# A change to a kernel

A Trainium2 kernel in raw Bass. Each change is traced through the code before it is run; then its result is given, and at the end why.

## The inputs

From the reference program:

~~~python
D_MODEL = 1024
BATCH = 1
SEQ = 512
DEPTH = 1
GRID_W = 64
N_Q_HEADS = 16
N_KV_HEADS = 4
HEAD_DIM = 64
ROPE_THETA = 10000.0
Q_BLOCK = 128
SSD_EXPAND = 2
D_INNER = SSD_EXPAND * D_MODEL
SSD_HEAD_DIM = 64
N_SSD_HEADS = D_INNER // SSD_HEAD_DIM
N_SSD_GROUPS = 4
D_STATE = 128
D_CONV = 5
CHUNK = 128
D_FF = 4 * D_MODEL
EPS = 1e-6
ATTN_Q_DIM = N_Q_HEADS * HEAD_DIM
ATTN_KV_DIM = N_KV_HEADS * HEAD_DIM
CONV_DIM = D_INNER + 2 * N_SSD_GROUPS * D_STATE
D_IN_PROJ = ATTN_Q_DIM + 2 * ATTN_KV_DIM + CONV_DIM + D_INNER + 2 * N_SSD_HEADS + 2 * D_MODEL
DEPTH_2 = 2
N_A = max(1, DEPTH_2 // 2)
N_B = DEPTH_2 - N_A
D_RNN = 1280
RNN_BLOCKS = 10
RNN_BW = D_RNN // RNN_BLOCKS
CONV_WIDTH = 4
LRU_C = 8.0
N_HEADS = 8
QK_NOPE = 128
QK_ROPE = 64
V_DIM = 128
KV_RANK = 256
Q_RANK = 384
ATTN_SCALE = (QK_NOPE + QK_ROPE) ** -0.5
_drawn_inputs = setup_inputs
def setup_inputs(seed=0):
    out = dict(first_inputs(seed))
    for name, value in second_inputs(seed + 1).items():
        if name != "x":
            out[name + "_2"] = value
    return out
def setup_inputs(seed=0):
    import zlib
    import numpy as np
    out = dict(_drawn_inputs(seed))
    spreads = {}
    factors = {'norm1_w': 8.0,
     'norm2_w': 5.822,
     'q_norm_w': 8.0,
     'k_norm_w': 8.0,
     'conv_b': 8.0,
     'ssd_D': 8.0,
     'ssd_norm_w': 8.0,
     'norm_a_2': 4.027,
     'b_rg_2': 8.0,
     'b_ig_2': 8.0,
     'norm_kv_2': 8.0,
     'kv_norm_2': 8.0,
     'norm_b_2': 8.0,
     'q_norm_2': 8.0,
     'final_norm_2': 2.839}
    for name, (base, spread) in spreads.items():
        noise = np.random.default_rng([zlib.crc32(name.encode()), seed]).standard_normal(out[name].shape)
        drawn = base * np.exp(spread * noise) if base else spread * noise
        out[name] = __import__('jax').numpy.asarray(drawn.astype(out[name].dtype))
    for name, factor in factors.items():
        out[name] = (out[name] * factor).astype(out[name].dtype)
    return out
~~~

## The kernel

This version passes the check below. Parts that the changes do not touch are left out, as marked.

~~~python
from contextlib import ExitStack
import concourse.bass as bass
from concourse import mybir
F32 = mybir.dt.float32
F32R = mybir.dt.float32r
BF16 = mybir.dt.bfloat16
ALU = mybir.AluOpType
ACT = mybir.ActivationFunctionType
AX = mybir.AxisListType.X
P = 128
D_MODEL, SEQ = 1024, 512
N_Q, N_KV, HD = 16, 4, 64
# ... lines 13 to 15 left out
N_HEADS, QK_NOPE, QK_ROPE, V_DIM, KV_RANK, Q_RANK = 8, 128, 64, 128, 256, 384
# ... lines 17 to 21 left out
NCH = SEQ // P
# ... lines 23 to 223 left out
        self.eng, self.sem, self.n = eng, sem, 0
# ... lines 225 to 229 left out
def build(nc, d):
    with ExitStack() as ctx:
# ... lines 232 to 234 left out
        def sem(name):
            return ctx.enter_context(nc.semaphore(name))
# ... lines 237 to 259 left out
        identb, mask_kq, mask_qk = (cstb[:, i * P:(i + 1) * P] for i in range(3))
# ... lines 261 to 269 left out
        with Arena():
# ... lines 271 to 274 left out
            with Arena():
                csB = sb("cs_rows", [P, 4, SEQ])
                Ex = sb("C_decayed", [P, 4, SEQ])
                Dm = sb("M", [P, 4, SEQ])
# ... lines 279 to 314 left out
            root_v = [sb(f"root{b}", [P, SEQ]) for b in range(2)]
            sil = [sb(f"gate_silu{b}", [P, SEQ]) for b in range(2)]
            yF = sb("y_full", [P, SEQ])
        with Arena():
            rope2 = (rs_ssd, rstd)
            turned_q = std
            ckH, ckL = sb("ckv_hi", [P, CKT, SEQ], F32R), sb("ckv_lo", [P, CKT, SEQ], F32R)
            cqH, cqL = sb("cq_hi", [P, CQT, SEQ], F32R), sb("cq_lo", [P, CQT, SEQ], F32R)
            krHL, krH = sb("krope_hi_over_lo", [P, SEQ], F32R), sb("krope_hi", [QK_ROPE + 1, SEQ], F32R)
            qrHH = [sb(f"qrope_hi_twice{b}", [P, SEQ], F32R) for b in range(2)]
            qrL = [sb(f"qrope_lo{b}", [QK_ROPE + 1, SEQ], F32R) for b in range(2)]
            knH, knL, qnH, qnL = ([sb(f"{n}{b}", [P, SEQ], F32R) for b in range(2)]
                                  for n in ("knope_hi", "knope_lo", "qnope_hi", "qnope_lo"))
            vm = sb("v_tok", [P, NCH, VHEADS, V_DIM])
            rstd_kv, gate_x3, den_sum = (sb(n, [P, SEQ]) for n in ("rstd_kv", "gate_third", "prob_sum"))
            G = [t[4], t[5], gate_x3]
            PT2 = sb("probs2", [P, NCH, SEQ])
            ckf = PT2[:, 0:CQT, :]
        bank = [ctx.enter_context(nc.psum_tensor(f"bank{i}", [P, SEQ], F32)) for i in range(8)]
        PST = CB = bank[2]
        XT, STF, STB, YP = bank[3:7]
        M, S, OP, DEN = bank[3:5], bank[5:7], bank[7], bank[4]
        ADA = bank[7]
        SCALE_ROWS, SCALE_TURNED = bank[3], bank[7]
        SHIFT_ROWS, SHIFT_TURNED = bank[4:6], (bank[6], bank[7])
        scale_rows = std[:, 0:ROW_W]
        shift_rows = [std[:, (q + 2) % 4 * P:((q + 2) % 4 + 1) * P] for q in range(N_PARTS)]
        shift_turned = [SHIFT_TURNED[q % 2][:, (2 * (q % 2) + q // 2) * P:(2 * (q % 2) + q // 2 + 1) * P] for q in range(N_PARTS)]
        ROW, OQ, OT = bank[0], (bank[7], bank[1]), bank[2]
        zth = [t[4][:, :], t[5][:, :]]
        sums_row = std
        t_yz = [xsF[0][:, :], xsF[1][:, :]]
        s_in, s_rates, tap_done, s_x, s_rope, s_x2, s_out = sem("inputs_in"), sem("rates_in"), sem("conv_first_tap"), [sem(f"x_in{b}") for b in range(2)], sem("rope_in"), sem("x_again"), sem("out_done")
        w_in = [sem(f"slab_in{b}") for b in range(RAW_RING)]
        hi_done, lo_done = sem("slab_hi"), sem("slab_lo")
        gemm_done = sem("tile_done")
        evac = [sem(f"tile_evacuated{b}") for b in range(8)]
        v_step, a_step = sem("vector_step"), sem("scalar_step")
        vec_prep = sem("vector_prep")
        ada_in, ada2_in = ([sem(f"{n}{b}") for b in range(w)] for n, w in (("ada_in", KT), ("ada2_in", 2)))
        ada_acc, ada_red, mod_ready = sem("ada_added"), sem("ada_reduced"), sem("mod_ready")
        c_th, c_ready = sem("silu_c"), sem("silu_c_ready")
        mod_sum, mod_kept, mod_turned, mod1_ready = (sem(n) for n in ("mod_rows", "mod_rows_kept", "mod1_turned", "mod1_ready"))
        n1_added = sem("n1_squares_added")
        sq_ready, stat_mm, std_ready, rstd_ready = sem("square"), sem("square_summed"), sem("std"), sem("rstd")
        rows_ready, rows_kept, qk_std, qk_inv = sem("rstd_rows"), sem("rstd_rows_kept"), sem("qk_std"), sem("qk_rstd")
        sq_added = sem("squares_added")
        nfull = sem("normed")
        hiA, hiB, hiC, hiY, hiK, hiX = (sem(f"hi_{n}") for n in "ABCYKX")
        rdyA, rdyB, rdyC, rdyY, rdyK, rdyX = (sem(f"ready_{n}") for n in "ABCYKX")
        dt_turned = sem("dt_turned")
        sp_x, sp_e = sem("softplus_arg"), sem("softplus_exp")
        a_ready, cs_done, cs_ev, tot_e, cs_sb, cs_dram = (sem(n) for n in ("dt_a", "cs_psum", "cs_tok", "decay_arg",
                                                                           "cs_rows_sb", "cs_rows_dram"))
        wdec, decb = sem("decay_state"), sem("decay_chunk")
        dt_floor, ln_ready, lncs_ready, raw_exp, exp_masked, x_kept = (sem(n) for n in (
            "dt_floor", "log_dt", "log_dt_minus_cs", "exponents", "exponents_masked", "x_by_token"))
        csb_in, e_ready, ed_ready = sem("cs_in"), sem("C_decay"), sem("M_exp")
        conv_th, conv_done, z_th = sem("conv_tanh"), sem("conv_done"), sem("z_tanh")
        xt_done, xs_sc, bt_done, bt_ev, cb_done = (sem(n) for n in ("x_turned", "x_scaled", "B_turned", "B_tok",
                                                                           "CB_psum"))
        m_ready, ce_ready, st_done, rec_done = sem("M_ready"), sem("CE_ready"), sem("states_psum"), sem("states_run")
        y_done, yz_ready = sem("y_psum"), sem("y_gated")
        k_ready, q_ready, fills = sem("k_ready"), sem("q_ready"), sem("fills")
        swapped, rot_step, rope_done = sem("halves_swapped"), sem("rotation_product"), sem("roped")
        turned = sem("pair_turned")
        qk_done, exp_done, pv_done, o_ev = sem("scores"), sem("probs"), sem("pv"), sem("attn_out")
        mx_done, mx_red, rows_done, row_ready = sem("max_scores"), sem("max_taken"), sem("max_row"), sem("max_row_in_q")
        mrg = sem("merged")
        lam_e, lam_l = sem("lam_exp"), sem("lam_ln")
        c20, rg_th, ig_th, t2_done, xbi_done, s_done, xbs_done = (sem(n) for n in (
            "conv2_first", "rg_tanh", "ig_tanh", "tanh_half", "gated_x", "sqrt_done", "gated_x_scaled"))
        xb_scaled, gt_scaled = sem("xb_scaled"), sem("gt_scaled")
        p_ready, a_exp, am1_done, a_full = (sem(n) for n in ("decay_variance", "decay", "decay_minus_one", "decay_full"))
        g_th = sem("gate_tanh")
        ck_x = sem("c_normed")
        kr_ready, kn_hi, qr_ready, qn_hi, gh_th = (sem(n) for n in (
            "krope", "kn_hi", "qrope", "qn_hi", "gate2_tanh"))
        qk2, exp2, pv2, o2, mxd2, mxr2, rows2, row2, yb = (sem(n) for n in (
            "scores2", "probs2", "pv2", "attn2_out", "max2_scores", "max2_taken", "max2_row", "max2_row_in_q", "attn2_gated"))
        fin_ready = sem("final_ready")
        lat_scaled, gh_scaled = sem("latent_scaled"), sem("gate2_scaled")
        den_added, den_done = sem("probs_added"), sem("denominator")
        rope2_in = sem("rope2_in")
        def wait_tile(eng, name):
            eng.wait_ge(gemm_done, TILES[name][0] + 1)
        def wait_evac(eng, name):
            b, used = BANK_OF[name]
            eng.wait_ge(evac[b], used + 1)
        def gb(name):
            return bank[BANK_OF[name][0]]
        def inc_evac(ins, name):
            ins.then_inc(evac[BANK_OF[name][0]], 1)
        def by_token(norm):
            return roots[:, NCH * ROOT_AT[norm]:NCH * (ROOT_AT[norm] + 1)]
        def r32(ap):
            return ap.bitcast(F32)
        block = ctx.enter_context(nc.Block())
        @block.sync
        def _(sp):
            for n, dst in (("prm", prm), ("cst", cst), ("cstb", cstb)):
                sp.dma_start(dst[:, :], d[n]).then_inc(s_in, 16)
            for half in range(2):
                k = slice(half * KT // 2, (half + 1) * KT // 2)
                sp.dma_start(xF[:, k, :], d["x"][:, k, :]).then_inc(s_x[half], 16)
            for p in range(KT):
                sp.dma_start(piece[p][:, :, :], d["ada"][p].rearrange("p (k n) -> p k n", k=2)).then_inc(ada_in[p], 16)
                if p == KT // 2:
                    sp.dma_start(raw[0][:, :], d["ws"][0]).then_inc(w_in[0], 16)
            for s in range(1, RAW_RING):
                sp.dma_start(raw[s][:, :], d["ws"][s]).then_inc(w_in[s], 16)
            sp.dma_start(tbc[:, :], d["tb"].partition_broadcast(P)).then_inc(s_rates, 16)
            whole = (N_SLABS - RAW_RING + 1) // RAW_RING * RAW_RING
            with sp.Fori(RAW_RING, whole, RAW_RING) as s0:
                for b in range(RAW_RING):
                    sp.wait_ge(lo_done, s0 + (b - RAW_RING + 1))
                    sp.dma_start(raw[b][:, :], d["ws"][bass.ds(s0 + b, 1)].rearrange("o p n -> (o p) n"))\
                        .then_inc(w_in[b], 16)
            for s in range(whole, N_SLABS):
                sp.wait_ge(lo_done, s - RAW_RING + 1)
                sp.dma_start(raw[s % RAW_RING][:, :], d["ws"][s]).then_inc(w_in[s % RAW_RING], 16)
            for m in range(KT):
                sp.wait_ge(fin_ready, m + 1)
                sp.dma_start(d["out"][m], xF[:, m, :]).then_inc(s_out, 16)
            sp.wait_ge(s_out, 16 * KT)
        @block.gpsimd
        def _(pool):
            def fill_attention():
                parts = [(vv[:, :, :, HD:HD + 1], 1.0)]
                parts += [(r32(kH[g][HD:HD + 1, :]), 1.0) for g in range(N_KV)]
                for n, (part, value) in enumerate(parts):
                    nc.gpsimd.memset(part, value).then_inc(fills, 1)
                    pool.wait_ge(fills, n + 1)
            def add_square(norm, k):
                n, step = STAT_AT[norm][0] + k, POOL_AT[norm] + k - 1
                pool.wait_ge(sq_ready, n + 1)
                if k == 1:
                    at = list(POOLED).index(norm)
                    pool.wait_ge(stat_mm, SUM_AT[list(POOLED)[at - 1] if at else "n1"])
                    first = sq[(n - 1) % 2]
                else:
                    pool.wait_ge(sq_added, step)
                    first = sq_sum
                nc.gpsimd.tensor_tensor(sq_sum[:, :], first[:, :], sq[n % 2][:, :], ALU.add).then_inc(sq_added, 1)
            squares = {}
            for i in range(1, PAIRS - 1):
                squares.setdefault(slab_of((between(i + 1) or [("so", N_GROUPS - 1, 0)])[0]) + (AHEAD + 1 if i + 1 in LATE_ROUND else 4), []).append(("ssd", i))
            for norm, kind in (("n2", "wo"), ("na", "m2"), ("nkv", "oa"), ("fin", "ob")):
                for m in range(1, POOLED[norm]):
                    tile = (kind, FQ - 1, m) if kind == "m2" else (kind, 1, m) if kind == "oa" else (kind, m)
                    squares.setdefault(min((TILES[tile][1] + TILES[tile][2] - 1) // BPS + RING, N_SLABS), []).append((norm, m))
            def add_probs(h):
                pool.wait_ge(exp2, NCH * h + 2)
                if h:
                    pool.wait_ge(den_done, h)
                nc.gpsimd.tensor_tensor(den_sum[:, P:SEQ], PT2[:, 0, P:SEQ], PT2[:, 1, P:SEQ], ALU.add).then_inc(den_added, 1)
                for c in range(2, NCH):
                    pool.wait_ge(exp2, NCH * h + c + 1)
                    pool.wait_ge(den_added, (NCH - 1) * h + c - 1)
                    nc.gpsimd.tensor_tensor(den_sum[:, c * P:SEQ], den_sum[:, c * P:SEQ], PT2[:, c, c * P:SEQ], ALU.add)\
                        .then_inc(den_added, 1)
            heads = {}
            for h in range(N_HEADS):
                last = ("gh", h + 2) if h + 2 < N_HEADS else ("qn", min(h + 1, N_HEADS - 1))
                at = (TILES[last][1] + TILES[last][2] - 1) // BPS + (1 if h + 2 < N_HEADS else RAW_RING)
                heads.setdefault(min(at, N_SLABS), []).append(h)
            def rotate(name):
                j = QK_AT[name]
                pool.wait_ge(s_rope, 16)
                pool.wait_ge(swapped, j + 1)
                if j:
                    pool.wait_ge(rope_done, j)
                nc.gpsimd.tensor_tensor(t[3][:, :], t[j % 2][:, :], rope1[:, 0, :], ALU.mult).then_inc(rot_step, 1)
                nc.gpsimd.tensor_tensor(t[2][:, :], t[2][:, :], rope1[:, 1, :], ALU.mult).then_inc(rot_step, 1)
            def mask_exponents(i):
                for dd in range(2):
                    half, sign = Dm[:, 2 * dd:2 * dd + 2, :].rearrange("p r (c l) -> p (r c) l", c=NCH), 1 - 2 * dd
                    pool.wait_ge(raw_exp, 2 * i + dd + 1)
                    nc.gpsimd.affine_select(half, half, pattern=[[0, 2 * NCH], [sign, P]], compare_op=ALU.is_ge, fill=-1e30,
                                            base=0, channel_multiplier=-sign).then_inc(exp_masked, 1)
            masked_at = {}
            for i in range(PAIRS):
                masked_at.setdefault(slab_of(between(i)[0]) + AHEAD + 1, []).append(i)
            turns = {}
            for name in QK:
                turns.setdefault(slab_of(name) + RING + (QK_AT[name] <= KVT), []).append(name)
            def fold_low(n):
                b = n % RING
                halves = [buf[:, :].rearrange("p (k two f) -> p k two f", two=2, f=FOLDED) for buf in (raw[n % RAW_RING], whi[b])]
                pool.wait_ge(hi_done, n + 1)
                nc.gpsimd.tensor_tensor(halves[1][:, :, 1, :], halves[0][:, :, 1, :], r32(halves[1][:, :, 0, :]), ALU.subtract)\
                    .then_inc(lo_done, 1)
            def low(n, done):
                b = n % RING
                pool.wait_ge(hi_done, done)
                nc.gpsimd.tensor_tensor(wlo[b][:, :], raw[n % RAW_RING][:, :], r32(whi[b][:, :]), ALU.subtract)\
                    .then_inc(lo_done, 1)
            fill_at = slab_of(("so", N_GROUPS - 1, KT - 1))
            folded = range(slab_of(("dt",)), slab_of(("dt",)) + KT // BPS)
            stops = sorted({0, folded.stop, fill_at, *turns, *squares, *heads, *masked_at, N_SLABS} - {n for n in (*turns, *squares) if n > N_SLABS})
            for s, end in zip(stops, stops[1:]):
                for name in turns.get(s, ()):
                    rotate(name)
                for i in masked_at.get(s, ()):
                    mask_exponents(i)
                for norm, k in squares.get(s, ()):
                    add_square(norm, k)
                for h in heads.get(s, ()):
                    add_probs(h)
                if s == fill_at:
                    pool.wait_ge(lo_done, s)
                    pool.wait_ge(rdyB, PAIRS)
                    fill_attention()
                turns_of_ring = (end - s) // POOL_TURN
                if turns_of_ring > 1:
                    with pool.Fori(s, s + turns_of_ring * POOL_TURN, POOL_TURN) as s0:
                        for j in range(POOL_TURN):
                            low(s + j, s0 + (j + 1))
                    s += turns_of_ring * POOL_TURN
                for n in range(s, end):
                    if n in folded:
                        fold_low(n)
                    else:
                        low(n, n + 1)
            for norm, k in squares.get(N_SLABS, ()):
                add_square(norm, k)
        @block.scalar
        def _(act):
            a = Steps(act, a_step)
            A = nc.scalar.activation
            state = {"hi": 0}
            def hi_upto(s):
                while state["hi"] <= min(s, N_SLABS - 1):
                    n = state["hi"]
                    act.wait_ge(w_in[n % RAW_RING], 16 * (n // RAW_RING + 1))
                    if n >= RING:
                        act.wait_ge(gemm_done, LAST_TILE.get(n - RING, 0) + 1)
                    A(whi[n % RING][:, :], raw[n % RAW_RING][:, :], ACT.Copy).then_inc(hi_done, 1)
                    state["hi"] += 1
            def tile_in(name):
                hi_upto(slab_of(name) + AHEAD)
                wait_tile(act, name)
            def square(norm, k, src, scale=1.0):
                n = STAT_AT[norm][0] + k
                if n >= 2:
                    who, steps = SQ_USED[n - 2]
                    act.wait_ge({"pe": stat_mm, "pool": sq_added, "ve": n1_added}[who], steps)
                A(sq[n % 2][:, :], src, ACT.Square, scale=scale).then_inc(sq_ready, 1)
            def root(norm, scale):
                act.wait_ge(stat_mm, SUM_AT[norm])
                A(by_token(norm), PST[:, 0:NCH], ACT.Sqrt, bias=eps, scale=scale).then_inc(std_ready, 1)
            def keep_rows(norm, out):
                act.wait_ge(rows_ready, ROOT_AT[norm] + 1)
                A(out[:, :], PST[:, :], ACT.Copy).then_inc(rows_kept, 1)
            act.wait_ge(s_in, 48)
            act.wait_ge(vec_prep, 1)
            A(cth, col("c", 0, KT), ACT.Tanh, scale=0.5).then_inc(c_th, 1)
            for k in range(KT):
                if k % (KT // 2) == 0:
                    act.wait_ge(s_x[k // (KT // 2)], 16)
                square("n1", k, xF[:, k, :])
            root("n1", 1.0 / D_MODEL)
            def keep_mod_rows(n):
                act.wait_ge(mod_sum, n + 1)
                if n == 0:
                    ins = A(scale_rows, SCALE_ROWS[:, 0:ROW_W], ACT.Copy)
                else:
                    if n == 3:
                        act.wait_ge(mod_turned, 1)
                    ins = A(shift_rows[n - 1], SHIFT_ROWS[(n - 1) % 2][:, 0:P], ACT.Copy)
                ins.then_inc(mod_kept, 1)
            keep_mod_rows(0)
            for q in range(N_PARTS):
                keep_mod_rows(q + 1)
                if q == 0:
                    hi_upto(0)
                act.wait_ge(mod1_ready, q + 2)
                for k in range(q * PART_KT, (q + 1) * PART_KT):
                    act.wait_ge(nfull, k + 1)
                    A(aH[:, k, :], xF[:, k, :], ACT.Identity, bias=modc[:, k:k + 1]).then_inc(hiA, 1)
                if q + 2 == N_PARTS:
                    hi_upto(1)
            hi_upto(3)
            def conv_act(name):
                q = CONV_AT[name]
                tile_in(name)
                wait_evac(act, name)
                if q >= 2:
                    act.wait_ge(conv_done, q - 1)
                A(t[2 + q % 2][:, :], t[q % 2][:, :], ACT.Tanh).then_inc(conv_th, 1)
            def gate_early(name):
# ... lines 606 to 654 left out
            for i in range(PAIRS):
# ... lines 656 to 667 left out
                for r in range(4):
                    h = (r // 2) * N_SSD + 2 * i + r % 2
                    for c in range(NCH):
                        w = slice(c * P, (c + 1) * P)
# ... lines 672 to 745 left out
            for h in range(N_Q):
                for c in range(NCH):
# ... lines 748 to 751 left out
                    A(PT[:, c, :], S[n % 2][:, :], ACT.Exp, scale=HD ** -0.5).then_inc(exp_done, 1)
# ... lines 753 to 905 left out
            for part in range(2):
                act.dma_start(rope2[part][:, :], d["rope2"][part]).then_inc(rope2_in, 16)
# ... lines 908 to 943 left out
            def key_hi(h):
                tile_in(("kn", h))
                A(knH[h % 2][:, :], gb(("kn", h))[:, :], ACT.Copy).then_inc(kn_hi, 1)
            def query_hi(h):
                tile_in(("qn", h))
                A(qnH[h % 2][:, :], gb(("qn", h))[:, :], ACT.Copy).then_inc(qn_hi, 1)
            def max_row2(h):
                act.wait_ge(rows2, h + 1)
                A(qrL[h % 2][QK_ROPE:QK_ROPE + 1, :], M[0][0:1, :], ACT.Copy, scale=-1.0).then_inc(row2, 1)
# ... lines 953 to 964 left out
            for rows in (slice(0, QK_ROPE), slice(QK_ROPE, P)):
                A(qrHH[0][rows, :], t[0][0:QK_ROPE, :], ACT.Copy).then_inc(tap_done, 1)
            gate_tanh2(1)
            max_row2(0)
            for h in range(N_HEADS):
                for c in range(NCH):
                    n = NCH * h + c
                    act.wait_ge(qk2, n + 1)
# ... lines 973 to 975 left out
                    A(PT2[:, c, c * P:SEQ], S[n % 2][:, c * P:SEQ], ACT.Exp,
                      scale=(QK_NOPE + QK_ROPE) ** -0.5).then_inc(exp2, 1)
# ... lines 978 to 996 left out
        def _(pe):
# ... lines 998 to 1010 left out
            def split_mm(out, lh, ll, rh, rl, first, last):
                mm(out, lh, rh, start=first, stop=False)
                mm(out, lh, rl, start=False, stop=False)
                return mm(out, ll, rh, start=False, stop=last)
# ... lines 1015 to 1018 left out
            def feature_tile(name, hi, lo, ready=None, mid=None):
                start(name)
                blocks = TILES[name][2]
                for k, (b, o) in enumerate(weights(name)):
# ... lines 1023 to 1029 left out
                    else:
                        ins = split_mm(gb(name)[:, :], whi[b][:, o:o + P], wlo[b][:, o:o + P], hi(k), lo(k), k == 0,
# ... lines 1032 to 1087 left out
            def keep_clock(out, count):
                for _ in range(count):
                    mm(out[:, 0:3 * P], identb, cstb[:, :], start=True, stop=True)
            def mod_sums(src, j):
# ... lines 1092 to 1094 left out
                for g in range(SUM_GROUPS):
                    r = slice(g * P // SUM_GROUPS, (g + 1) * P // SUM_GROUPS)
# ... lines 1097 to 1103 left out
            def scale_piece(p):
                pe.wait_ge(ada_in[p], 16)
                for kk in range(2):
                    k = 2 * p + kk
                    for j in range(ROW_GROUPS):
                        r = slice(j * P // ROW_GROUPS, (j + 1) * P // ROW_GROUPS)
# ... lines 1110 to 1113 left out
            def shift_part(q):
# ... lines 1115 to 1119 left out
                for k in range(KT):
                    for j in range(PART_KT):
                        r = slice(j * P // PART_KT, (j + 1) * P // PART_KT)
# ... lines 1123 to 1183 left out
            for dd, tri in ((0, trif), (1, trib)):
                r = slice(dd * N_SSD, (dd + 1) * N_SSD)
                mm(by_chunk[:, :, r], tri, aT[:, :, r], start=True, stop=True)
            for c in range(NCH):
                for dd, tri in ((0, trif), (1, trib)):
                    r = slice(dd * N_SSD, (dd + 1) * N_SSD)
# ... lines 1190 to 1202 left out
            for i in range(PAIRS):
# ... lines 1204 to 1211 left out
                if pg == 0:
# ... lines 1213 to 1219 left out
                    for c in range(NCH):
                        w = slice(c * P, (c + 1) * P)
# ... lines 1222 to 1243 left out
                halves = [slice(hh * HD, (hh + 1) * HD) for hh in range(2)]
                for c in range(NCH):
                    w = slice(c * P, (c + 1) * P)
# ... lines 1247 to 1259 left out
            def value_tiles():
                blk = list(weights(("v", 0)))
                for c in range(NCH):
                    start(("v", c))
                    for k in range(KT):
                        b, o = blk[KVT * k]
                        ins = split_mm(gb(("v", c))[:, 0:W2], aH[:, k, c * P:(c + 1) * P], aL[:, k, c * P:(c + 1) * P],
# ... lines 1267 to 1270 left out
            def scores_for_max(h, i):
# ... lines 1272 to 1277 left out
                mm(M[i % 2][:, :], qHH[h % Q_RING][:, i * P:(i + 1) * P], kHL[h // 4][:, :], start=True,
# ... lines 1279 to 1286 left out
            def scores(h, c):
# ... lines 1288 to 1292 left out
                w = slice(c * P, (c + 1) * P)
                if n >= 2:
                    pe.wait_ge(exp_done, n - 1)
                mm(S[n % 2][:, :], kHL[g][:, w], qHH[b][:, :], start=True, stop=False)
                mm(S[n % 2][:, :], kH[g][:, w], qL[b][:, :], start=False, stop=True).then_inc(qk_done, 1)
# ... lines 1298 to 1382 left out
                for m in range(KT):
                    feature_tile(("m2", f, m), in_b, in_b_lo, (rdyB, 24 + KT * f))
                    if f == FQ - 1 and m:
                        stat("na", m - 1)
            for kind, n in RNN_STEPS:
                if kind == "gates":
                    for w in ("rg", "ig"):
                        feature_tile((w, n), lambda k: xH[n % XB][:, :], lambda k: xL[n % XB][:, :], (rdyX, n))
                elif (kind, n) == ("xb", 0):
                    pe.wait_ge(nfull, 2 * KT)
                    feature_tile((kind, n), in_a, in_a_lo, (rdyA, 2 * KT), mid=lambda: stat("na", KT - 1))
                    rows("na")
                else:
                    feature_tile((kind, n), in_a, in_a_lo)
            def in_y(k):
                return bH[:, k, :] if k < KT else yH[k - KT][:, :]
            def in_y_lo(k):
                return bL[:, k, :] if k < KT else yL[k - KT][:, :]
            pe.wait_ge(mod_ready, 2)
            pe.wait_ge(rows_kept, 2)
            for part in range(2):
                k0 = part * RNN_HALF
                for m in range(KT):
                    feature_tile(("oa", part, m), lambda k: in_y(k0 + k), lambda k: in_y_lo(k0 + k),
                                 lambda k: (rdyB, 24 + KT * FQ + k0 + k + 1) if k0 + k < KT else (rdyY, k0 + k - KT + 1))
            wait_evac(pe, ("oa", 0, 1))
            feature_tile(("ck", 0), in_a, in_a_lo, (rdyA, 3 * KT), mid=lambda: stat("nkv", KT - 1))
            rows("nkv")
            feature_tile(("ck", 1), in_a, in_a_lo)
            feature_tile(("kr",), in_a, in_a_lo)
            def latent_squares(i):
                if i == 0:
                    pe.wait_ge(rows_kept, 3)
                    for j in range(CKT):
                        stat("ckv", j)
                elif i >= CQT - 1:
                    pe.wait_ge(ck_x, CKT)
                    for j in range(i - 1 if i == CQT else 0, i):
                        stat("cq", j)
            for i in range(CQT):
                feature_tile(("cq", i), in_b, in_b_lo, (rdyB, 24 + KT * FQ + KT), mid=lambda: latent_squares(i))
                if i == 0:
                    rows("ckv")
            def values_tiles(g):
                w4 = VHEADS * V_DIM
                blk = list(weights(("vh", g, 0)))
                for c in range(NCH):
                    start(("vh", g, c))
                    w = slice(c * P, (c + 1) * P)
                    for k in range(CKT):
                        pe.wait_ge(rdyK, k + 1)
                        b, o = blk[VHEADS * k]
                        ins = split_mm(gb(("vh", g, c))[:, :], ckH[:, k, w], ckL[:, k, w],
                                       whi[b][:, o:o + w4], wlo[b][:, o:o + w4], k == 0, k == CKT - 1)
                    ins.then_inc(gemm_done, 1)
                    if (g, c) == (0, 1):
                        latent_squares(CQT)
            def key_tile(h):
                feature_tile(("kn", h), lambda k: ckH[:, k, :], lambda k: ckL[:, k, :])
            def query_rope_tile(u):
                feature_tile(("qr", u), lambda k: cqH[:, k, :], lambda k: cqL[:, k, :], (rdyK, CKT))
            def query_tile(h):
                feature_tile(("qn", h), lambda k: cqH[:, k, :], lambda k: cqL[:, k, :], (rdyK, CKT))
            def scores_for_max2(h, i):
                n = NCH * h + i
                b = h % 2
                if i == 0:
                    pe.wait_ge(kr_ready, 1)
                    pe.wait_ge(kn_hi, h + 1)
                    if h:
                        pe.wait_ge(qr_ready, h + 1)
                    else:
                        pe.wait_ge(tap_done, FIRST_ROPE + 3)
                    pe.wait_ge(qn_hi, h + 1)
                    if h:
                        pe.wait_ge(row2, h)
                if i == 1 and h >= 2:
                    pe.wait_ge(o2, h - 1)
                if n >= 2:
                    pe.wait_ge(mxr2, n - 1)
# ... lines 1463 to 1470 stand in the diff
                    ins = nc.tensor.transpose(M[0][:, i * P:(i + 1) * P], mx[h % 2][:, i:i + 1].broadcast_to([P, P]), ident)
                ins.then_inc(rows2, 1)
            def scores2(h):
                b = h % 2
                pe.wait_ge(row2, h + 1)
                pe.wait_ge(qr_ready, h + 1)
                wait_evac(pe, ("kn", h))
                wait_evac(pe, ("qn", h))
                for c in range(NCH):
                    n = NCH * h + c
                    w, q = slice(c * P, (c + 1) * P), slice(c * P, SEQ)
# ... lines 1482 to 1491 stand in the diff
                    pe.wait_ge(o2, h)
                q = slice(c * P, SEQ)
                mm(OP[:, q], vm[:, c, h % VHEADS, :], PT2[:, c, q], start=(c == 0), stop=(c == NCH - 1)).then_inc(pv2, 1)
            def denominator(h):
                pe.wait_ge(den_added, (NCH - 1) * (h + 1))
                if h + 1 < N_HEADS:
                    pe.wait_ge(mxr2, NCH * (h + 2))
                mm(DEN[:, 0:P], ones, PT2[:, 0, 0:P], start=True, stop=True)
                mm(DEN[:, P:SEQ], ones, den_sum[:, P:SEQ], start=True, stop=True).then_inc(den_done, 1)
            values_tiles(0)
            key_tile(0)
            rows("cq")
            feature_tile(("gh", 0), in_b, in_b_lo)
            query_rope_tile(0)
            query_tile(0)
            def half_of_maxima(h, half):
                for i in (2 * half, 2 * half + 1):
                    scores_for_max2(h, i)
            feature_tile(("gh", 1), in_b, in_b_lo, mid=lambda: half_of_maxima(0, 0))
            for c in range(NCH):
                wait_evac(pe, ("vh", 0, c))
            half_of_maxima(0, 1)
            row_of_max2(0)
            for h in range(N_HEADS):
                scores2(h)
                if h + 1 < N_HEADS:
                    if h % 2:
                        query_rope_tile((h + 1) // 2)
                    key_tile(h + 1)
                    query_tile(h + 1)
                    if h + 2 < N_HEADS:
                        feature_tile(("gh", h + 2), in_b, in_b_lo, mid=lambda: half_of_maxima(h + 1, 0))
                        half_of_maxima(h + 1, 1)
                for c in range(NCH):
                    wait_evac(pe, ("vh", h // VHEADS, c))
                for c in range(NCH):
                    values2(h, c)
                    if c < 2 and h + 2 == N_HEADS:
                        half_of_maxima(h + 1, c)
                    if c == 2 and h + 1 < N_HEADS:
                        row_of_max2(h + 1)
                denominator(h)
                if (h + 1) % VHEADS == 0 and h + 1 < N_HEADS:
                    values_tiles((h + 1) // VHEADS)
            tile_pair((("ob", 0), ("ob", 1)), in_a, in_a_lo, lambda k: (rdyA, 4 * KT + k + 1))
            for m in range(2, KT):
                feature_tile(("ob", m), in_a, in_a_lo)
                stat("fin", m - 1)
            stat("fin", KT - 1)
            rows("fin")
        @block.vector
        def _(ve):
            v = Steps(ve, v_step)
            V = nc.vector
            ve.wait_ge(s_in, 48)
            v(V.memset(eps, EPS))
            v(V.tensor_scalar(cwh, prm[:, PCOL["cw"][0]:PCOL["cw"][0] + 6 * 24], 0.5, None, ALU.mult))
            v(V.tensor_scalar(w05, col("ssdn", 0, PAIRS), 0.5, None, ALU.mult))
            V.tensor_scalar(hbr, prm[:, PCOL["brg"][0]:PCOL["brg"][0] + 2 * RT], 0.5, None, ALU.mult).then_inc(vec_prep, 1)
            V.tensor_tensor(fold, ident[:, 0:FOLDED], ident[:, FOLDED:P], ALU.add).then_inc(vec_prep, 1)
            V.scalar_tensor_tensor(lt[:, 0:RT], col("lam", 0, RT), -1.0, col("lam", 0, RT), ALU.mult, ALU.min)\
                .then_inc(lam_e, 1)
            ve.wait_ge(c_th, 1)
            v(V.tensor_scalar(csl, cth, 0.5, 0.5, ALU.mult, ALU.add))
            v.settle()
            V.tensor_tensor(csl, csl, col("c", 0, KT), ALU.mult).then_inc(c_ready, 1)
            ve.wait_ge(c_ready, 1)
            def ada_add(p, into):
                k = p % KT
                src = piece2[p % 2]
                ve.wait_ge(ada2_in[p % 2], 16 * ((p - KT) // 2 + 1))
                if k == 0:
                    V.tensor_scalar(into[:, :], src[:, :], csl[:, 0:1], None, ALU.mult).then_inc(ada_acc, 1)
                else:
                    ve.wait_ge(ada_acc, p - KT)
                    V.scalar_tensor_tensor(into[:, :], src[:, :], csl[:, k:k + 1], into[:, :], ALU.mult,
                                           ALU.add).then_inc(ada_acc, 1)
            def ada_finish(j):
                ve.wait_ge(ada_red, j)
                w = slice(2 * KT * j, 2 * KT * (j + 1))
                sums = ADA[:, :].rearrange("p (b g r) -> p g b r", b=NCH, g=SUM_GROUPS)[:, :, :, 0]
                V.tensor_tensor(modc[:, w].rearrange("p (g b) -> p g b", g=SUM_GROUPS), sums,
# ... lines 1574 to 1616 left out
            def shift_finish(q):
                ve.wait_ge(mod_turned, q + 2)
                w = slice(q * PART_KT, (q + 1) * PART_KT)
# ... lines 1620 to 1666 left out
            def conv_taps(name):
# ... lines 1668 to 1676 left out
                for n, j in enumerate((0, 1, 3, 4)):
                    sh = j - 2
                    o = slice(max(0, -sh), SEQ - max(0, sh))
                    s = slice(max(0, sh), SEQ + min(0, sh))
# ... lines 1681 to 1744 left out
            for i in range(PAIRS):
# ... lines 1746 to 1766 left out
                for n in (1, 2):
                    v.settle()
                    for dd, slot, src in ((0, n, n - 1), (1, 2 - n, 3 - n)):
                        ps = (STF, STB)[dd]
                        c = n if dd == 0 else 3 - n
                        for hh in range(2):
                            hp = slice(hh * HD, (hh + 1) * HD)
# ... lines 1774 to 1825 left out
            def half_inverse(name, half):
                ve.wait_ge(qk_std, QK_AT[name] + 1)
                src, w = std_last if name == QK[-1] else std, slice(half * SEQ // 2, (half + 1) * SEQ // 2)
                v(V.reciprocal(rstd[:, w], src[:, w]))
            def turn_k(j):
# ... lines 1831 to 1833 left out
                for hh in range(2):
                    g, hp = 2 * j + hh, slice(hh * HD, (hh + 1) * HD)
# ... lines 1836 to 1851 left out
            def split_q(h):
                b, u = h % Q_RING, h // 2
                own, other = (slice(0, HD), slice(HD, P)) if h % 2 == 0 else (slice(HD, P), slice(0, HD))
                if h >= Q_RING:
                    ve.wait_ge(qk_done, NCH * (h - Q_RING + 1))
                v(V.tensor_copy(qHH[b][own, :], qF[own, u, :]))
                v(V.tensor_copy(qHH[b][other, :], qF[own, u, :]))
                v.settle()
                V.tensor_tensor(qL[b][0:HD, :], qF[own, u, :], r32(qHH[b][own, :]), ALU.subtract).then_inc(q_ready, 1)
# ... lines 1861 to 1874 left out
            def max_of(h, i):
# ... lines 1876 to 1878 left out
                V.tensor_reduce(mx[h % 2][:, i:i + 1], M[i % 2][:, :], AX, ALU.max).then_inc(mx_red, 1)
# ... lines 1880 to 2094 left out
            v(V.memset(r32(krH[QK_ROPE:QK_ROPE + 1, :]), 1.0))
# ... lines 2096 to 2110 left out
            R = QK_ROPE
# ... lines 2112 to 2121 left out
            def rope_key():
                ve.wait_ge(rope2_in, 32)
# ... lines 2124 to 2127 left out
                v(turn_halves(slice(0, R)))
                v.settle()
                v(V.tensor_copy(krHL[0:R, :], t[0][0:R, :]))
                v(V.tensor_copy(krH[0:R, :], t[0][0:R, :]))
                v.settle()
                V.tensor_tensor(krHL[R:P, :], t[0][0:R, :], r32(krHL[0:R, :]), ALU.subtract).then_inc(kr_ready, 1)
                ve.wait_ge(kr_ready, 1)
            def rope_queries(u):
# ... lines 2136 to 2140 left out
                ins = turn_halves(slice(0, P))
# ... lines 2142 to 2156 left out
            def key_low(h):
                b = h % 2
                ve.wait_ge(kn_hi, h + 1)
                inc_evac(V.tensor_tensor(knL[b][:, :], gb(("kn", h))[:, :], r32(knH[b][:, :]), ALU.subtract), ("kn", h))
            def query_low(h):
                b = h % 2
                ve.wait_ge(qn_hi, h + 1)
                inc_evac(V.tensor_tensor(qnL[b][:, :], gb(("qn", h))[:, :], r32(qnH[b][:, :]), ALU.subtract), ("qn", h))
            def query_rope(h):
                b, own, other = h % 2, slice(h % 2 * R, h % 2 * R + R), slice((h + 1) % 2 * R, (h + 1) % 2 * R + R)
                if b == 0 and h:
                    rope_queries(h // 2)
                if h >= 2:
                    ve.wait_ge(qk2, NCH * (h - 1))
                v(V.tensor_copy(qrHH[b][own, :], t[0][own, :]))
                v(V.tensor_copy(qrHH[b][other, :], t[0][own, :]))
                v.settle()
                V.tensor_tensor(qrL[b][0:R, :], t[0][own, :], r32(qrHH[b][own, :]), ALU.subtract).then_inc(qr_ready, 1)
            def first_query_rope_low():
                ve.wait_ge(tap_done, FIRST_ROPE + 3)
                V.tensor_tensor(qrL[0][0:R, :], t[0][0:R, :], r32(qrHH[0][0:R, :]), ALU.subtract).then_inc(qr_ready, 1)
            def max2_of(h, which=range(NCH)):
                for i in which:
                    ve.wait_ge(mxd2, NCH * h + i + 1)
                    if i == 0 and h >= 2:
                        ve.wait_ge(rows2, h - 1)
                    V.tensor_reduce(mx[h % 2][:, i:i + 1], M[i % 2][:, 0:(i + 1) * P], AX, ALU.max).then_inc(mxr2, 1)
# ... lines 2184 to 2332 left out
~~~

## The check

Each version is built for the chip and then run in the instruction-level simulator with its race detector on. The run must end, and the outputs must be finite and agree with the reference within bounds. A version can fail by a data race, a semaphore race, a deadlock, NaN or inf, wrong values, a read of memory that it has not written, or a refusal by the build. The simulator fills memory that was never written with NaN and refuses most reads of bytes that still belong to an earlier tile.

## Change 1, to the kernel above

~~~diff
--- before.py
+++ after.py
@@ -1463,8 +1463,13 @@
                 w, keys = slice(i * P, (i + 1) * P), (i + 1) * P
                 out = M[i % 2][:, 0:keys]
                 mm(out, qnH[b][:, w], knH[b][:, 0:keys], start=True, stop=False)
-                mm(out, qrHH[b][:, w], krHL[:, 0:keys], start=False, stop=False)
-                mm(M[i % 2][:, w], identb, mask_qk, start=False, stop=True).then_inc(mxd2, 1)
+                if i % 2:
+                    before = slice((i - 1) * P, i * P)
+                    mm(M[0][:, before], identb, mask_qk, start=False, stop=True).then_inc(mxd2, 1)
+                    mm(M[1][:, w], identb, mask_qk, start=False, stop=False)
+                ins = mm(out, qrHH[b][:, w], krHL[:, 0:keys], start=False, stop=(i % 2 == 1))
+                if i % 2:
+                    ins.then_inc(mxd2, 1)
             def row_of_max2(h):
                 pe.wait_ge(mxr2, NCH * (h + 1))
                 for i in range(NCH):
@@ -1482,10 +1487,17 @@
                     if n >= 2:
                         pe.wait_ge(exp2, n - 1)
                     out = S[n % 2][:, q]
-                    split_mm(out, knH[b][:, w], knL[b][:, w], qnH[b][:, q], qnL[b][:, q], True, False)
+                    mm(out, knH[b][:, w], qnH[b][:, q], start=True, stop=False)
+                    if c % 2:
+                        before = slice((c - 1) * P, c * P)
+                        mm(S[0][:, before], identb, mask_kq, start=False, stop=True).then_inc(qk2, 1)
+                        mm(S[1][:, w], identb, mask_kq, start=False, stop=False)
+                    mm(out, knH[b][:, w], qnL[b][:, q], start=False, stop=False)
+                    mm(out, knL[b][:, w], qnH[b][:, q], start=False, stop=False)
                     mm(out, krHL[:, w], qrHH[b][:, q], start=False, stop=False)
-                    mm(out, krH[:, w], qrL[b][:, q], start=False, stop=False)
-                    mm(S[n % 2][:, w], identb, mask_kq, start=False, stop=True).then_inc(qk2, 1)
+                    ins = mm(out, krH[:, w], qrL[b][:, q], start=False, stop=(c % 2 == 1))
+                    if c % 2:
+                        ins.then_inc(qk2, 1)
             def values2(h, c):
                 pe.wait_ge(exp2, NCH * h + c + 1)
                 if c == 0 and h:
~~~

### Trace

1. The diff, hunk by hunk.
 - `scores_for_max2`: an even `i` now issues two matmuls into `M[0]` (bank 3) and no increment. An odd `i` opens `M[1]` (bank 4), adds the mask of `i-1` into `M[0][:, before]` with the first `mxd2` increment, adds its own mask to `M[1][:, w]`, then issues the rope product with the second increment.
 - `scores2`: the same shape on `S[0]`, `S[1]` (banks 5, 6) and `qk2`. `split_mm` is written out as three matmuls, and `krH`·`qrL` becomes the last one of an odd `c`.

2. Are the pairs always complete? `half_of_maxima(h, half)` runs `i in (2 * half, 2 * half + 1)`, and it is the only printed caller. For `half = 0` that is 0, 1; for `half = 1` it is 2, 3. In `scores2` the loop is `for c in range(NCH)` with NCH = 4, so 0,1 and 2,3. Each head gives four `mxd2` and four `qk2` increments, as before. Since n = 4h + i, n % 2 equals i % 2, so the literal `M[0]`, `S[0]` are the even members' banks.

3. Is the deferred mask at the right columns? For i = 1, `before` is 0:128, the `w` of i = 0, and the even `out` was `M[0][:, 0:128]`. For i = 3, `before` is 256:384, the `w` of i = 2, inside `out` 0:384. In `scores2` at c = 3, `before` is 256:384 while c = 2 wrote 256:512, so it is the diagonal block. Both agree with the old `w`.

4. Does the odd matmul's `start=True` destroy the even bank's unfinished sum? The Trainium skill's PSUM page states that `first_mm` clears bits over the one 2 KiB bank containing the output, on the quadrants written. Bank 4 is cleared at i = 1 and bank 3 is not, so the mask onto `M[0]` finds its bits set and adds. Likewise bank 6 against bank 5. The mask onto `M[1][:, w]` follows a write of 0:(i+1)*128 that covers `w`; the mask onto `S[1][:, w]` follows a write of c*128:512 that covers `w`. Both accumulate.

5. Arithmetic. The same products are summed: H·H, H·L, L·H, rope, rope low, mask. `split_mm(out, lh, ll, rh, rl)` issued lh·rh, lh·rl, ll·rh; the expansion issues `knH`·`qnH`, `knH`·`qnL`, `knL`·`qnH`, which matches. For odd members the mask is added earlier. Allowed entries receive the mask's contribution in a different place in the sum, and masked ones still get theirs before either reader starts. No term is lost.

6. `mxd2` for head h, traced against the reader.
 - i = 0: two matmuls, count 4h.
 - i = 1: mask on bank 3 gives 4h+1; the rope product gives 4h+2.
 - i = 2: the PE waits `mxr2` ≥ 4h+1. The vector reduce of i = 0 waits `mxd2` ≥ 4h+1, already issued by the PE.
 - i = 3: waits `mxr2` ≥ 4h+2, whose reduce needs 4h+2, issued at the end of i = 1.
 - next head, i = 0: waits `mxr2` ≥ 4h+3, satisfied from i = 2, whose increment came at i = 3.
 The TensorE page says matmuls complete in program order, so an increment on the bank-3 mask also covers the earlier products into bank 3. The vector cannot be reading bank 3 during that mask, because it waits for that very increment.

7. Does an odd member write its bank while the previous content is being read? At i = 1, n-1 = 4h, so every maximum of the previous head is taken. At i = 3, the reduce of i = 1 is done. For head 0, i = 1 has no `mxr2` wait, since n = 1; its first write is at the same program point as before and only later writes change.

8. A new ordering needs care: at i = 1 with h ≥ 2 the PE waits `o2` ≥ h-1, and the `mxd2` of i = 0 now lies behind it. Could the engine raising `o2` first wait for that maximum? The output of head h-2 rests on `denominator(h-2)`, which the PE issued in loop trip h-2, while these maxima are issued in trip h-1. So the PE has already supplied what that output needs. For the last head, h = 7, `values2(6, 0)` waits `o2` ≥ 6 before `half_of_maxima(7, 0)`, so the wait at i = 1 is already met. For heads 2 to 6 the vector's order of `max2_of(h)` against that output is in lines 2184 onward, left out. A cycle needs the vector to put a maximum of head h before an output two heads older. No printed line shows that.

9. Other waits at i = 1: `mxr2` ≥ 4h needs only the previous head, whose `mxd2` counts are complete. The operand waits are at i = 0 and unchanged, and they precede both members.

10. `qk2` for head h.
 - c = 0: waits `exp2` ≥ 4h-1, no increment.
 - c = 1: waits `exp2` ≥ 4h, the last exponential of head h-1, already signalled in trip h-1; then 4h+1 and 4h+2.
 - c = 2: waits `exp2` ≥ 4h+1; its exponential waits `qk2` ≥ 4h+1, issued.
 - c = 3: waits `exp2` ≥ 4h+2; then 4h+3 and 4h+4.
 At h = 7 the last count is 32, the last exponential's need. ACT lines 973 to 975 are left out, but `values2` and `denominator` of h-1 precede `scores2(h)` on the PE, so nothing printed there newly waits.

11. Do readers of `qk2` as a release still hold? `query_rope` waits `qk2` ≥ 4(h-1) before rewriting `qrHH[b]` and `qrL[b]`, last used by head h-2. That count is now carried by the c = 3 product of `krH` with `qrL`, the last read of them, so the release is sound. The early 4h+3 is not a multiple of 4 and releases only the exponential of c = 2.

12. Banks between the members of a pair: `row_of_max2` rewrites `M[0]` only after all four maxima, and `max_row2` reads it after `rows2`; i = 0 waits `row2` ≥ h. `DEN` is `bank[4]`, issued outside a pair. No tile is issued inside `half_of_maxima` or within `scores2`, so banks 3 and 5 stay untouched between an even member and its mask.

13. Operand legality: `identb`, `mask_qk`, `mask_kq` in bf16 go through the same `mm`, with 128-column outputs inside one bank. Each even group still ends with a `stop=True` on the diagonal block; each odd one ends over its whole output.

14. Weighing. Counts, columns and accumulate bits all close. The riskiest new access is the delayed mask onto `M[0]` after `M[1]` is opened; bank-wide clearing and `ve.wait_ge(mxd2, NCH * h + i + 1)` close it. The remaining doubt is the `o2` wait ahead of the even increment, where the vector's loop is unseen; the printed PE order makes a cycle unlikely. The forecast is a pass.

Verdict before the run: it passes the check (chance of passing: 86 in 100).

### Result

The version passed the check. It also gave the right result on a Trainium2 chip.

## Why change 1 passed

A near version produced NaN or inf:

~~~text
NonfiniteError: dt.float32@bank5_set:[[512, 128], [1, 512]]_acted has 84 nonfinite elements, 0.128173828125%
~~~

From that version to this one (the hunks that bear on the fault; 3 others are left out):

~~~diff
--- before.py
+++ after.py
@@ -464,16 +464,11 @@
                     tile = (kind, FQ - 1, m) if kind == "m2" else (kind, 1, m) if kind == "oa" else (kind, m)
                     squares.setdefault(min((TILES[tile][1] + TILES[tile][2] - 1) // BPS + RING, N_SLABS), []).append((norm, m))
-            def mask_probs(h):
-                for c in range(NCH):
-                    own = PT2[:, c, c * P:(c + 1) * P]
-                    pool.wait_ge(exp2, NCH * h + c + 1)
-                    nc.gpsimd.affine_select(own, own, pattern=[[1, P]], compare_op=ALU.is_ge, fill=0.0, base=0,
-                                            channel_multiplier=-1).then_inc(masked2, 1)
             def add_probs(h):
-                pool.wait_ge(masked2, NCH * (h + 1))
+                pool.wait_ge(exp2, NCH * h + 2)
                 if h:
                     pool.wait_ge(den_done, h)
                 nc.gpsimd.tensor_tensor(den_sum[:, P:SEQ], PT2[:, 0, P:SEQ], PT2[:, 1, P:SEQ], ALU.add).then_inc(den_added, 1)
                 for c in range(2, NCH):
+                    pool.wait_ge(exp2, NCH * h + c + 1)
                     pool.wait_ge(den_added, (NCH - 1) * h + c - 1)
                     nc.gpsimd.tensor_tensor(den_sum[:, c * P:SEQ], den_sum[:, c * P:SEQ], PT2[:, c, c * P:SEQ], ALU.add)\
@@ -1489,9 +1488,17 @@
                         pe.wait_ge(exp2, n - 1)
                     out = S[n % 2][:, q]
-                    split_mm(out, knH[b][:, w], knL[b][:, w], qnH[b][:, q], qnL[b][:, q], True, False)
+                    mm(out, knH[b][:, w], qnH[b][:, q], start=True, stop=False)
+                    if c % 2:
+                        before = slice((c - 1) * P, c * P)
+                        mm(S[0][:, before], identb, mask_kq, start=False, stop=True).then_inc(qk2, 1)
+                        mm(S[1][:, w], identb, mask_kq, start=False, stop=False)
+                    mm(out, knH[b][:, w], qnL[b][:, q], start=False, stop=False)
+                    mm(out, knL[b][:, w], qnH[b][:, q], start=False, stop=False)
                     mm(out, krHL[:, w], qrHH[b][:, q], start=False, stop=False)
-                    mm(out, krH[:, w], qrL[b][:, q], start=False, stop=True).then_inc(qk2, 1)
+                    ins = mm(out, krH[:, w], qrL[b][:, q], start=False, stop=(c % 2 == 1))
+                    if c % 2:
+                        ins.then_inc(qk2, 1)
             def values2(h, c):
-                pe.wait_ge(masked2, NCH * h + c + 1)
+                pe.wait_ge(exp2, NCH * h + c + 1)
                 if c == 0 and h:
                     pe.wait_ge(o2, h)
~~~

The easiest break is the delayed mask. `S[0]` is left open after `c` even, `S[1]` is opened with `start=True`, and only then does `mm(S[0][:, before], identb, mask_kq, ...)` arrive. The skill page on PSUM says `first_mm` clears bits only in the output's own bank, so bank 6's opening leaves bank 5's bits set and the mask adds. The first `qk2` increment of the pair sits on that mask, so the `ACT.Exp` read of bank 5 cannot precede it.

The near version shows what the mask prevents. Its `scores2` had no `mask_kq` and ended with `krH`·`qrL`; `mask_probs` zeroed future keys only after the exponential. The subtracted maximum, which `max_row2` writes into `qrL`, comes from scores masked by `mask_qk`, so it does not bound a future key's score. The inputs' norm weights are scaled up to 8 times, and `ACT.Exp` overflowed: the message names `bank5_set`, which is `S[0]`, `_acted`, with 84 nonfinite elements of [128, 512] (84/65536 = 0.128%). That the 84 are future keys is likely; the message lists no positions. The deciding rule, mask before the exponential, comes from the code with this message.

The trace in hindsight. Steps 4 and 6 decided it: bits are cleared in one bank only, and the even increment rides on its mask. Step 5 holds the point that the near version's message confirms: masked entries "still get theirs before either reader starts". It did not spell out that an unmasked score could overflow the exponential. 

Steps 8 and 10 rested partly on left-out lines: the vector loop after 2184 and ACT lines 973 to 975. The pass settles for the simulator the doubt in step 8, the `o2` wait now ahead of the even `mxd2` increment; the separate chip run, with the right result, settles it there.

To carry over. When a causal mask moves around an exponential whose subtracted maximum covers only allowed keys, check that the mask still lands before the exponential reads the scores. If the mask is deferred past another group's `start=True`, check that the two groups lie in different PSUM banks, or in different quadrants of one bank, and that the reader's increment is on the mask or later.
